# A change to a kernel

A Trainium2 kernel in raw Bass. Each change is traced through the code before it is run; then its result is given, and at the end why.

## The inputs

From the reference program:

~~~python
D_MODEL = 1024
BATCH = 1
SEQ = 256
DEPTH = 2
HEAD_DIM = 64
ROPE_THETA = 10000.0
LN_EPS = 1e-5
A_HEADS = 8
IDX_HEADS = 8
IDX_DIM = 32
DSA_TOPK = 256
DSA_QBLOCK = 128
B_HEADS = 8
B_GROUPS = ((128, 1), (512, 4), (2048, 16))
B_QBLOCK = 128
C_HEADS = 8
MOBA_BLOCK = 256
MOBA_TOPK = 3
MOBA_QCHUNK = 32
N_EXPERTS = 64
N_GROUPS = 8
TOPK_GROUPS = 4
TOP_K = 8
EXPERT_DIM = 256
SHARED_DIM = 256
ROUTED_SCALE = 2.5
ALPHA = (2 * DEPTH) ** 0.25
BETA = (8 * DEPTH) ** -0.25
IN_WIDTHS = (A_HEADS * HEAD_DIM, HEAD_DIM, HEAD_DIM, IDX_HEADS * IDX_DIM, IDX_DIM, IDX_HEADS,
             B_HEADS * HEAD_DIM, B_HEADS * HEAD_DIM, B_HEADS * HEAD_DIM,
             C_HEADS * HEAD_DIM, C_HEADS * HEAD_DIM, C_HEADS * HEAD_DIM,
             D_MODEL, D_MODEL, D_MODEL)
IN_WIDTH = sum(IN_WIDTHS)
kernel_name = 'hybrid_dsa_dilated_moba_moe_block'
F32 = jnp.float32
_drawn_inputs = setup_inputs
def setup_inputs(seed: int = 0) -> dict:
    key = jax.random.key(seed)
    ks = jax.random.split(key, 24)
    D, L = D_MODEL, DEPTH
    nrm = lambda k, shape, s: jax.random.normal(k, shape, F32) * s
    return {
        'x': nrm(ks[0], (BATCH, SEQ, D), 1.0),
        'c': nrm(ks[1], (BATCH, D), 1.0),
        'ada_w': nrm(ks[2], (L, D, 6 * D), 0.1 * D ** -0.5),
        'ada_b': nrm(ks[3], (L, 6 * D), 0.01),
        'w_in': nrm(ks[4], (L, D, IN_WIDTH), D ** -0.5),
        'ik_norm_g': 1.0 + nrm(ks[5], (L, IDX_DIM), 0.02),
        'ik_norm_b': nrm(ks[6], (L, IDX_DIM), 0.02),
        'w_br_a': nrm(ks[7], (L, A_HEADS * HEAD_DIM, D), (A_HEADS * HEAD_DIM) ** -0.5),
        'w_br_b': nrm(ks[8], (L, B_HEADS * HEAD_DIM, D), (B_HEADS * HEAD_DIM) ** -0.5),
        'w_br_c': nrm(ks[9], (L, C_HEADS * HEAD_DIM, D), (C_HEADS * HEAD_DIM) ** -0.5),
        'w_out': nrm(ks[10], (L, D, D), BETA * D ** -0.5),
        'ln1_g': 1.0 + nrm(ks[11], (L, D), 0.02),
        'ln1_b': nrm(ks[12], (L, D), 0.02),
        'w_router': nrm(ks[13], (L, D, N_EXPERTS), D ** -0.5),
        'router_bias': nrm(ks[14], (L, N_EXPERTS), 0.01),
        'w_gate': nrm(ks[15], (L, N_EXPERTS, D, EXPERT_DIM), D ** -0.5),
        'w_up': nrm(ks[16], (L, N_EXPERTS, D, EXPERT_DIM), D ** -0.5),
        'w_down': nrm(ks[17], (L, N_EXPERTS, EXPERT_DIM, D), BETA * EXPERT_DIM ** -0.5),
        'ws_gate': nrm(ks[18], (L, D, SHARED_DIM), D ** -0.5),
        'ws_up': nrm(ks[19], (L, D, SHARED_DIM), D ** -0.5),
        'ws_down': nrm(ks[20], (L, SHARED_DIM, D), BETA * SHARED_DIM ** -0.5),
        'ln2_g': 1.0 + nrm(ks[21], (L, D), 0.02),
        'ln2_b': nrm(ks[22], (L, D), 0.02),
    }
def setup_inputs(seed=0):
    import zlib
    import numpy as np
    out = dict(_drawn_inputs(seed))
    spreads = {}
    factors = {}
    for name, (base, spread) in spreads.items():
        noise = np.random.default_rng([zlib.crc32(name.encode()), seed]).standard_normal(out[name].shape)
        drawn = base * np.exp(spread * noise) if base else spread * noise
        out[name] = __import__('jax').numpy.asarray(drawn.astype(out[name].dtype))
    for name, factor in factors.items():
        out[name] = (out[name] * factor).astype(out[name].dtype)
    return out
~~~

## The kernel

This version passes the check below. Parts that the changes do not touch are left out, as marked.

~~~python
from contextlib import ExitStack
# ... lines 2 to 7 stand in the diff
P = 128
NEG = -1.0e30
SELECTED = -5.0e29
LIMIT = 64
def build(nc, x, cT, ada_w, adaT_b, ada_b, w_in, ik_gb, w_br_a, w_br_b, w_br_c, w_out, ln_gb,
          w_router, router_bias, w_gate, w_up, w_down, ws_gate, ws_up, ws_down,
          ident_c, perm_c, rope_c, ropei_tok_c, mask_c, before_c, slot_c, out):
    L, D, WIN = w_in.shape
    S = x.shape[0]
    E, F = w_gate.shape[1], w_gate.shape[3]
    DH, IH, ID = 64, 8, 32
    KD = D // P
    KF = F // P
    NT = S // P
    SC = 512
# ... lines 23 to 29 left out
    KALL = sum(KEYS)
    A_Q, A_SMALL, B_Q, B_K, B_V, C_Q, C_K, C_V, G_A = 0, 512, 936, 1448, 1960, 2472, 2984, 3496, 4008
# ... lines 32 to 46 stand in the diff
    NP = E // 2
    with ExitStack() as ctx:
        def sb(name, shape, dt=F32):
            return ctx.enter_context(nc.sbuf_tensor(name, shape, dt))
# ... lines 51 to 61 stand in the diff
        ropei_tok = sb("ropei_tok", [P, 2, NT, ID // 2])
        masks = sb("masks", [P, 3, KALL])
# ... lines 64 to 76 stand in the diff
        esum = sb("esum", [P, 4, NT])
        rden = sb("rden", [P, 4, NT])
# ... lines 79 to 90 stand in the diff
        def part(*shape):
# ... lines 92 to 107 left out
        oT = [part(4, S) for _ in range(3)]
# ... lines 109 to 114 left out
        lg = yacc[:].rearrange("p t d -> p (t d)")[:, 0:4 * KALL].rearrange("p (a n) -> p a n", a=4)
        pT = part(2, KALL)
# ... lines 117 to 132 stand in the diff
        ki_done = sb("ki_done", [P, 1])
# ... lines 134 to 143 left out
            (rbias[:].rearrange("p l e -> p (l e)"), router_bias.rearrange("l e -> (l e)").partition_broadcast(P)),
# ... lines 145 to 151 stand in the diff
        wd_free = sem("wd_free")
# ... lines 153 to 156 left out
        acc_ready = sem("acc_ready")
        mod_done = sem("mod_done")
        mod_read = sem("mod_read")
        xT_done = sem("xT_done")
        uT_ready = sem("uT_ready")
# ... lines 162 to 181 left out
        gb_done = sem("gb_done")
        eg_ready = sem("eg_ready")
        merged_done = sem("merged_done")
# ... lines 185 to 187 left out
        norm_done = sem("norm_done")
        router_done = sem("router_done")
# ... lines 190 to 193 left out
        sh_down = sem("sh_down")
# ... lines 195 to 197 left out
        def per_layer(name):
            return [sem(f"{name}{l}") for l in range(L)]
# ... lines 200 to 210 stand in the diff
        pool_chain = sem("pool_chain")
        out_stored = sem("out_stored")
        class Chain:
            def __init__(self, eng, s):
                self.eng, self.s, self.n, self.turn = eng, s, 0, 0
            def __call__(self, ins):
# ... lines 217 to 236 stand in the diff
                    sp.wait_ge(acc_ready, N_ADA * l + j + 1)
                elif kind in rope_at:
# ... lines 239 to 262 stand in the diff
                elif kind in WIN_AT or kind == "gate":
                    c0 = WIN_AT[kind] if kind in WIN_AT else G_A + j * SC
                    w = SMALL if kind == "small" else SC
# ... lines 266 to 274 stand in the diff
                elif kind == "ln":
# ... lines 276 to 287 stand in the diff
                for m, w in enumerate((w_gate, w_up)):
                    sp.dma_start(experts[:, slot, :, m, :],
                                 w[l, bass.ds(e0, 2)].rearrange("e (p k) c -> p e (k c)", k=KD)).then_inc(gu_landed[slot], 16)
                if used is not None:
                    sp.wait_ge(wd_free, used)
# ... lines 293 to 308 stand in the diff
            sp.wait_ge(norm_done, 2 * L)
            sp.dma_start(out.rearrange("(t p) d -> p t d", p=P), xs[:]).then_inc(out_stored, 16)
            sp.wait_ge(out_stored, 16)
        @block.gpsimd
        def _(pool):
# ... lines 314 to 327 left out
        def _(pe):
# ... lines 329 to 336 left out
            def contract(dst, lhs, rhs, n):
# ... lines 338 to 357 stand in the diff
                    pe.wait_ge(rope_done, NROPE * l + r - 1)
# ... lines 359 to 365 stand in the diff
                    for b in range(blocks):
                        if r >= 2:
                            pe.wait_ge(raw_ready, NROPE * l + r - 1)
                        if name == "small" and b == 0:
                            for h in range(2):
                                ins = contract(pb[64 * h:64 * h + 64, r % 2, 0:S], lambda k: w[:, k, 0:DH],
                                               lambda k: uT[:, k, :], KD)
                        else:
# ... lines 374 to 381 stand in the diff
                        for t in range(NT):
# ... lines 383 to 385 left out
                            if g == 0:
                                contract(pb[:, 4 + t, 0:DH], lhs, lambda k: w[:, k, DH:2 * DH], KD)
                                ins = contract(pb[:, 4 + t, DH:DH + ID + IH], lhs, lambda k: w[:, k, 384:384 + ID + IH], KD)
# ... lines 389 to 397 stand in the diff
                pe.wait_ge(kiT_ready, l + 1)
                pe.wait_ge(rope_done, NROPE * (l + 1))
# ... lines 400 to 409 left out
            ORDER = [(br, h) for br in (1, 2, 0) for h in range(8)]
# ... lines 411 to 437 left out
            def attention(l):
                for i in range(HC + 3):
# ... lines 440 to 443 left out
                    if 3 <= i:
# ... lines 445 to 465 stand in the diff
                    for t in range(NT):
# ... lines 467 to 474 stand in the diff
                ins.then_inc(router_done, 1)
# ... lines 476 to 508 left out
            def compact(l):
                for k in range(KD):
                    for t in range(NT):
# ... lines 512 to 525 stand in the diff
                    pe.wait_ge(xg0_ready[l], n)
                    pe.wait_ge(gu_landed[slot], landed)
# ... lines 528 to 534 left out
                def turn(n, read):
# ... lines 536 to 554 stand in the diff
                    pe.wait_ge(hgT_ready[l], n)
                    pe.wait_ge(wd_landed[slot], landed)
# ... lines 557 to 584 left out
            for l in range(L):
                pe.wait_ge(consts_landed, 16 * N_CONSTS)
# ... lines 587 to 596 stand in the diff
                branches(l)
                mix_out(l)
                pe.wait_ge(norm_done, 2 * l + 1)
                transpose_x(2 * l + 1)
                router(l)
                wait_item(pe, l, ("sh_gu", 0))
                w = ring_ap(l, ("sh_gu", 0))
# ... lines 604 to 609 stand in the diff
# ... lines 610 to 615 left out
        def _(act):
            def cp(dst, src):
                return nc.scalar.copy(dst, src)
# ... lines 619 to 622 left out
            def rotary(l, r):
                act.wait_ge(proj_done, NROPE * l + r + 1)
                if r >= 2:
                    act.wait_ge(rope_done, NROPE * l + r - 1)
                cp(raw[:, r % 2, :], pb[:, r % 2, 0:S]).then_inc(raw_ready, 1)
# ... lines 628 to 651 left out
            def all_tokens(l):
                with act.Fori(0, E // 4) as i:
                    for e in range(4):
# ... lines 655 to 657 left out
                        nc.scalar.activation(eh[:], pb[:, 0, :], ACT.Exp, scale=-1.0).then_inc(a_exp[l], 1)
                        if e % 2:
# ... lines 660 to 667 stand in the diff
                def step(i, q, last=False):
                    n = i * 2 + (q + 1)
                    act.wait_ge(gu_free, i * 2 + (NP * l + q + 1))
                    nc.scalar.activation(sig, pb[:, 2, 0:F], ACT.Exp, scale=-1.0).then_inc(sig_ready[l], 1)
                    if not last:
# ... lines 673 to 681 stand in the diff
# ... lines 682 to 685 left out
            for l in range(L):
# ... lines 687 to 710 left out
                for j in range(NGB):
# ... lines 712 to 718 stand in the diff
                act.wait_ge(sh_gu_done, l + 1)
                nc.scalar.activation(eh[:], pb[:, 0, :], ACT.Exp, scale=-1.0).then_inc(sh_exp, 1)
# ... lines 721 to 727 left out
        def _(dve):
# ... lines 729 to 736 left out
            def mod_evacuate(l, j):
                dve.wait_ge(mod_done, N_ADA * l + j + 1)
# ... lines 739 to 776 stand in the diff
            def rotary(l, r):
                q = 2 if r in (5, 6) else 0
                dve.wait_ge(raw_ready, NROPE * l + r + 1)
                if r:
                    dve.wait_ge(rope_done, NROPE * l + r)
                v.tensor_tensor(ropetmp[:, 0, :], raw[:, r % 2, :], rope[:, q, :], ALU.mult)
                dve.wait_ge(perm_done, NROPE * l + r + 1)
                link(v.tensor_tensor(ropetmp[:, 1, :], pb[:, 2 + r % 2, 0:S], rope[:, q + 1, :], ALU.mult))
                v.tensor_tensor(ROPE_DST[r], ropetmp[:, 0, :], ropetmp[:, 1, :], ALU.add).then_inc(rope_done, 1)
            def indexer_keys(l):
                dve.wait_ge(tok_read, NTOK * l + 2)
                for t in range(NT):
                    ins = v.bn_stats(stats[:, t, :], ki_rows[:, t, 0:ID])
                link(ins)
                for t in range(NT):
                    ins = v.bn_aggr(mv[:, t, :], stats[:, t, :])
                link(ins)
                v.tensor_scalar(small[:, 2:4], mv[:, :, 1], EPS, None, ALU.add).then_inc(var_ready, 1)
                dve.wait_ge(rstd_ready, 3 * l + 1)
                kn = ki_tmp
                for t in range(NT):
                    ins = v.tensor_scalar(kn[:, t, :], ki_rows[:, t, 0:ID], mv[:, t, 0:1], small[:, 4 + t:5 + t],
                                          ALU.subtract, ALU.mult)
                link(ins)
                for t in range(NT):
                    ins = v.tensor_tensor(kn[:, t, :], kn[:, t, :], ikgb[:, l, 0, :], ALU.mult)
                link(ins)
                for t in range(NT):
                    ins = v.tensor_tensor(kn[:, t, :], kn[:, t, :], ikgb[:, l, 1, :], ALU.add)
                link(ins)
                H = ID // 2
                x1, x2 = kn[:, :, 0:H], kn[:, :, H:ID]
                v.tensor_tensor(ki_prod[:, 0], x1, ropei_tok[:, 0], ALU.mult)
                v.tensor_tensor(ki_prod[:, 1], x2, ropei_tok[:, 1], ALU.mult)
                v.tensor_tensor(ki_prod[:, 2], x2, ropei_tok[:, 0], ALU.mult)
                link(v.tensor_tensor(ki_prod[:, 3], x1, ropei_tok[:, 1], ALU.mult))
                dst = ki_tok[:, 0:NT * P].rearrange("p (t c i) -> p t c i", t=NT, c=4)
                for c in range(4):
                    v.tensor_tensor(dst[:, :, c, 0:H], ki_prod[:, 0], ki_prod[:, 1], ALU.subtract)
                    ins = v.tensor_tensor(dst[:, :, c, H:ID], ki_prod[:, 2], ki_prod[:, 3], ALU.add)
                link(v.tensor_scalar(wi[:], ki_rows[:, :, ID:ID + IH], float(IH) ** -0.5, None, ALU.mult))
                ins = v.tensor_copy(ki_done[:], wi[:, 0, 0:1])
                ins.then_inc(ki_ready, 1)
# ... lines 820 to 859 left out
            def sigmoid_den(a, link=link):
                link(v.tensor_scalar(a, a, 1.0, None, ALU.add))
                link(v.reciprocal(a, a))
            def merge(l):
# ... lines 864 to 876 stand in the diff
                for t, half in PARTS:
# ... lines 878 to 957 left out
            def all_tokens(l):
# ... lines 959 to 977 left out
                for t, half in PARTS:
                    o = slice(half * 512, half * 512 + 512)
                    ins = v.tensor_tensor(yacc[:, t, o], yacc[:, t, o], g_bc[:, 1, o], ALU.mult)
# ... lines 981 to 989 stand in the diff
# ... lines 990 to 1005 left out
                def step(i, q, turn=0):
# ... lines 1007 to 1010 left out
                    v.tensor_tensor(h_tok, sig, pb[:, 2, F:2 * F], ALU.mult).then_inc(h_tok_ready[l], 1)
                    if turn < NP - 1:
# ... lines 1013 to 1022 stand in the diff
# ... lines 1023 to 1034 left out
                for t, half in PARTS:
                    o = slice(half * 512, half * 512 + 512)
# ... lines 1037 to 1049 stand in the diff
                        logits(l, i)
# ... lines 1051 to 1070 left out
    P, NEG = 128, np.float32(-1.0e30)
    NT = S // P
# ... lines 1073 to 1095 left out
        count = np.zeros(d.shape, np.int64)
# ... lines 1097 to 1103 left out
def kernel(**inputs):
# ... lines 1105 to 1109 left out
    L, D, KD = g["w_in"].shape[0], g["w_in"].shape[1], 8
# ... lines 1111 to 1126 left out
    for name, a in arrays.items():
        a = _np.ascontiguousarray(a)
        given[f"in_{name}"] = a
        args.append(nc.dram_tensor(f"in_{name}", a.shape, _mybir.dt.from_np(a.dtype), kind="ExternalInput").ap())
    args.append(nc.dram_tensor("out_0", g["x"].shape[1:], F32, kind="ExternalOutput").ap())
# ... lines 1132 to 1134 left out
~~~

## The check

Each version is built for the chip and then run in the instruction-level simulator with its race detector on. The run must end, and the outputs must be finite and agree with the reference within bounds. A version can fail by a data race, a semaphore race, a deadlock, NaN or inf, wrong values, a read of memory that it has not written, or a refusal by the build. The simulator fills memory that was never written with NaN and refuses most reads of bytes that still belong to an earlier tile. The race detector takes semaphore waits and drains, with what follows from them, as order. Queue order serves between TensorE's matmuls and transposes, except in the row-tile case below; on another engine it does not order a compute instruction's write after an earlier compute instruction's read, whatever the distance. It also counts as data races, when nothing orders them, two engines on one PSUM bank and 32-partition quadrant, reads included; two matmuls from different row tiles of one tiling mode into one bank and quadrant; and two Pool instructions in which different Q7 cores both read or both write the same 16 partitions, the cores being counted from each operand's start partition. A wait on an engine's compute instruction covers its earlier compute instructions. Most reads of SBUF or PSUM bytes last written under another tensor's name are refused, padding included.

## Change 1, to the kernel above

~~~diff
--- before.py
+++ after.py
@@ -2,6 +2,7 @@
 import concourse.bass as bass
 from concourse import mybir
 F32 = mybir.dt.float32
+F32R = mybir.dt.float32r
 ALU = mybir.AluOpType
 ACT = mybir.ActivationFunctionType
 AX = mybir.AxisListType
@@ -32,15 +33,32 @@
     SMALL = B_Q - A_SMALL
     assert WIN == G_A + 3 * D and D == 1024 and NT == 2 and F == 256
     N_ADA = 6 * D // SC
-    RING = 3
-    items = [("ada", j) for j in range(N_ADA)]
-    items += [("qa", 0), ("small", 0), ("qb", 0), ("kb", 0), ("vb", 0), ("qc", 0), ("kc", 0), ("vc", 0)]
-    for br in range(3):
-        items += [("gate", 2 * br), ("br", br), ("gate", 2 * br + 1)]
-    items += [("wout", 0), ("wout", 1), ("ln", 0), ("sh_gu", 0), ("sh_d", 0), ("ln", 1)]
-    NI = len(items)
-    WAVES = {it: n for n, it in enumerate(items)}
-    DMAS_OF = {"sh_gu": 2, "sh_d": 2, "ln": 2}
+    items = [(0, "ada", j) for j in range(4)]
+    for l in range(L):
+        for n, name in enumerate(("qa", "small", "qb", "kb", "vb", "qc", "kc", "vc")):
+            items += [(l, name, 0), (l, "ada", 4 + n)]
+        for n in range(6):
+            items += [(l, "gate", n), (l, "br", n)]
+            if l < L - 1 and n in (1, 2, 3, 4):
+                items.append((l + 1, "ada", n - 1))
+        items += [(l, "wout", 0), (l, "wout", 1), (l, "ln", 0), (l, "sh_gu", 0), (l, "router", 0), (l, "sh_d", 0),
+                  (l, "ln", 1), (l, "scratch", 0)]
+    UNITS, UNIT = 6, KD * F
+    ONE_UNIT = ("br", "ln", "router", "sh_d", "scratch")
+    N_DMAS = {"sh_gu": 2, "ln": 2, "scratch": 0}
+    start, landed, before_in = {}, {}, {}
+    owner, count, pos = [None] * UNITS, [0] * UNITS, 0
+    for it in items:
+        size = 1 if it[1] in ONE_UNIT else 2
+        if pos + size > UNITS:
+            pos = 0
+        start[it] = pos
+        before_in[it] = {owner[u] for u in range(pos, pos + size)} - {None}
+        for u in range(pos, pos + size):
+            owner[u] = it
+        count[pos] += 16 * N_DMAS.get(it[1], 1)
+        landed[it] = count[pos]
+        pos = (pos + size) % UNITS
     WIN_AT = {"qa": A_Q, "small": A_SMALL, "qb": B_Q, "kb": B_K, "vb": B_V, "qc": C_Q, "kc": C_K, "vc": C_V}
     NROPE, NTOK, NIDX, NGB = 23, 6, NT * IH, 3 * KD
     CAP = 64
@@ -51,11 +69,23 @@
         def sem(name):
             return ctx.enter_context(nc.semaphore(name))
         pb = ctx.enter_context(nc.psum_tensor("pb", [P, 8, 512], F32))
-        ring = sb("ring", [P, RING, KD * SC])
+        ring = sb("ring", [P, UNITS * UNIT])
         experts = sb("experts", [P, 2, 2, 3, KD * F])
         xs = sb("xs", [P, NT, D])
-        uT = sb("uT", [P, KD, S])
-        yacc = sb("yacc", [P, NT, D])
+        with ExitStack() as shared:
+            def fp32(name, shape):
+                return shared.enter_context(nc.sbuf_tensor(name, shape, F32))
+            uT = fp32("uT", [P, KD, S])
+            acc = fp32("acc", [P, 2, SC])
+            yacc = fp32("yacc", [P, NT, D])
+            hbuf = fp32("hbuf", [P, 4 * S])
+            eh = fp32("eh", [P, KF * S])
+            sg = fp32("sg", [P, 2, S])
+        u_half = sb("u_half", [P, 2, NT, KD, P], F32R)
+        y_half = sb("y_half", [P, 2, D], F32R)
+        choose = sb("choose", [P, NT, P], F32R)
+        unchoose = sb("unchoose", [P, 2, S], F32R)
+        weigh = sb("weigh", [P, NT, P])
         ident = sb("ident", [P, P])
         perm = sb("perm", [P, 2, P])
         rope = sb("rope", [P, 4, S])
@@ -64,13 +94,11 @@
         CAUSAL, DILATED, INDEXED = 0, 1, 2
         ones = sb("ones", [P, P])
         g_bc = sb("g_bc", [P, 2, D])
-        modT = sb("modT", [P, 4, KD])
+        modT = sb("modT", [P, L, 4, KD])
         adaT_bias = sb("adaT_bias", [P, L, 4, KD])
         ikgb = sb("ikgb", [P, L, 2, ID])
         rbias = sb("rbias", [P, L, E])
         silu_c = sb("silu_c", [P, 3, KD])
-        acc = sb("acc", [P, 2, SC])
-        sg = sb("sg", [P, 2, S])
         small = sb("small", [P, 64])
         stats = sb("stats", [P, 4, 6])
         negmax = sb("negmax", [P, 4, NT])
@@ -79,12 +107,11 @@
         gates = sb("gates", [P, NT, E])
         rt = sb("rt", [P, 5, NT, E])
         top8 = sb("top8", [P, NT, 8, 8])
-        hbuf = sb("hbuf", [P, 4 * S])
+        gate_of = sb("gate_of", [P, 1])
         before = sb("before", [P, P])
         slots = sb("slots", [P, CAP])
         place = sb("place", [P, NT, E])
         flag = sb("flag", [P, 1], mybir.dt.int32)
-        eh = sb("eh", [P, KF * S])
         powc = sb("powc", [P, 2])
         lend = experts[:, 1].rearrange("p e m n -> p (e m n)")
         at = [0]
@@ -117,16 +144,6 @@
         raw = eh[:].rearrange("p (a n) -> p a n", a=2)
         ropetmp = hbuf[:, 512:1024].rearrange("p (a n) -> p a n", a=2)
         hT = hbuf[:, 0:KF * S].rearrange("p (k n) -> p k n", k=KF)
-        u_tok = uT[:].rearrange("p k n -> p (k n)").rearrange("p (t k c) -> p t k c", t=NT, k=KD)
-        yflat = yacc[:].rearrange("p t d -> p (t d)")
-        xg = yflat[:, 0:D].rearrange("p (k s) -> p k s", k=KD)
-        ysb = yflat[:, D:2 * D]
-        h_tok = hbuf[:, 0:F]
-        hgT = hbuf[:, F:2 * F].rearrange("p (k s) -> p k s", k=KF)
-        choose = hbuf[:, 2 * F:3 * F].rearrange("p (t s) -> p t s", t=NT)
-        weigh = hbuf[:, 3 * F:4 * F].rearrange("p (t s) -> p t s", t=NT)
-        weighT = eh[:].rearrange("p (a n) -> p a n", a=2)
-        sig = sg[:, 0, :]
         ki_rows = sb("ki_rows", [P, NT, ID + IH])
         ki_tmp = sb("ki_tmp", [P, NT, ID])
         ki_prod = sb("ki_prod", [P, 4, NT, ID // 2])
@@ -145,7 +162,7 @@
         ]
         N_CONSTS = len(CONST_LOADS)
         consts_landed = sem("consts_landed")
-        ring_landed = [sem(f"ring_landed{i}") for i in range(RING)]
+        ring_landed = [sem(f"ring_landed{u}") for u in range(UNITS)]
         gu_landed = [sem(f"gu_landed{i}") for i in range(2)]
         wd_landed = [sem(f"wd_landed{i}") for i in range(2)]
         gu_free = sem("gu_free")
@@ -200,11 +217,12 @@
         a_gu, a_exp, a_h, a_down, a_yacc, a_chain = (per_layer(n) for n in (
             "all_gu", "all_exp", "all_h", "all_down", "all_yacc", "all_chain"))
         utok_done, utok_ready = per_layer("utok_done"), per_layer("utok_ready")
+        utok_hi = per_layer("utok_hi")
         choose_ready, weigh_ready = per_layer("choose_ready"), per_layer("weigh_ready")
         xg_done, xg0_ready, xg1_ready = per_layer("xg_done"), per_layer("xg0_ready"), per_layer("xg1_ready")
         sig_ready, h_tok_ready = per_layer("sig_ready"), per_layer("h_tok_ready")
-        turned, hgT_ready, weighT_ready = per_layer("turned"), per_layer("hgT_ready"), per_layer("weighT_ready")
-        y0_done, y0_read, y1_read = per_layer("y0_done"), per_layer("y0_read"), per_layer("y1_read")
+        turned, hgT_ready, unchoose_ready = per_layer("turned"), per_layer("hgT_ready"), per_layer("unchoose_ready")
+        y0_done, y_hi, y_ready = per_layer("y0_done"), per_layer("y_hi"), per_layer("y_ready")
         scattered, c_chain = per_layer("scattered"), per_layer("compact_chain")
         yg_ready = sem("yg_ready")
         dve_chain = sem("dve_chain")
@@ -217,20 +235,23 @@
                 ins.then_inc(self.s, 1)
                 self.n += 1
                 self.eng.wait_ge(self.s, self.turn + self.n)
-        def ring_slot(l, item):
-            return (l * NI + WAVES[item]) % RING
         def ring_ap(l, item):
-            return ring[:, ring_slot(l, item)]
-        def dmas_upto(n_global):
-            return sum(DMAS_OF.get(items[n % NI][0], 1) for n in range(n_global % RING, n_global + 1, RING))
+            o = start[(l,) + item] * UNIT
+            return ring[:, o:o + UNIT * (1 if item[0] in ONE_UNIT else 2)]
         def wait_item(eng, l, item):
-            n = l * NI + WAVES[item]
-            eng.wait_ge(ring_landed[n % RING], 16 * dmas_upto(n))
+            eng.wait_ge(ring_landed[start[(l,) + item]], landed[(l,) + item])
+        def scratch(l):
+            a = ring_ap(l, ("scratch", 0))
+            return (a[:, 0:D].rearrange("p (k s) -> p k s", k=KD),
+                    a[:, D:D + F],
+                    a[:, D + F:D + 2 * F],
+                    a[:, D + 2 * F:D + 3 * F].rearrange("p (k s) -> p k s", k=KF),
+                    weigh)
         block = ctx.enter_context(nc.Block())
         @block.sync
         def _(sp):
-            def used(n):
-                l, (kind, j) = n // NI, items[n % NI]
+            def used(item):
+                l, kind, j = item
                 rope_at = {"qa": 4, "qb": 11, "kb": 15, "qc": 19, "kc": 23}
                 tok_at = {"small": 2, "vb": 4, "vc": 6}
                 if kind == "ada":
@@ -239,24 +260,27 @@
                     sp.wait_ge(proj_done, NROPE * l + rope_at[kind])
                 elif kind in tok_at:
                     sp.wait_ge(tok_done, NTOK * l + tok_at[kind])
-                elif kind == "gate":
+                elif kind in ("gate", "br"):
                     sp.wait_ge(gb_done, NGB * l + 4 * (j + 1))
-                elif kind == "br":
-                    sp.wait_ge(gb_done, NGB * l + KD * (j + 1))
                 elif kind == "wout":
                     sp.wait_ge(y_done, 4 * l + 2 * (j + 1))
                 elif kind == "ln":
                     sp.wait_ge(norm_done, 2 * l + j + 1)
                 elif kind == "sh_gu":
                     sp.wait_ge(sh_gu_done, l + 1)
+                elif kind == "router":
+                    sp.wait_ge(router_done, l + 1)
+                elif kind == "sh_d":
+                    sp.wait_ge(sh_down, l + 1)
                 else:
-                    sp.wait_ge(sh_down, l + 1)
-            def load_item(l, m):
-                n = l * NI + m
-                kind, j = items[m]
-                if n >= RING:
-                    used(n - RING)
-                dst, s = ring[:, n % RING], ring_landed[n % RING]
+                    sp.wait_ge(norm_done, 2 * l + 2)
+            def load_item(item):
+                l, kind, j = item
+                if kind == "scratch":
+                    return
+                for it in sorted(before_in[item], key=items.index):
+                    used(it)
+                dst, s = ring_ap(l, (kind, j)), ring_landed[start[item]]
                 if kind == "ada":
                     sp.dma_start(dst.rearrange("p (k c) -> p k c", k=KD),
                                  ada_w[l, :, j * SC:(j + 1) * SC].rearrange("(p k) c -> p k c", k=KD)).then_inc(s, 16)
@@ -266,9 +290,9 @@
                     sp.dma_start(dst.rearrange("p (k c) -> p k c", k=KD)[:, :, 0:w],
                                  w_in[l, :, c0:c0 + w].rearrange("(p k) c -> p k c", k=KD)).then_inc(s, 16)
                 elif kind == "br":
-                    w = (w_br_a, w_br_b, w_br_c)[j]
+                    w, c0 = (w_br_a, w_br_b, w_br_c)[j // 2], (j % 2) * SC
                     sp.dma_start(dst.rearrange("p (b c) -> p b c", b=4),
-                                 w[l].rearrange("(b p) c -> p b c", p=P)).then_inc(s, 16)
+                                 w[l, :, c0:c0 + SC].rearrange("(b p) c -> p b c", p=P)).then_inc(s, 16)
                 elif kind == "wout":
                     sp.dma_start(dst.rearrange("p (k c) -> p k c", k=KD),
                                  w_out[l, :, j * SC:(j + 1) * SC].rearrange("(k p) c -> p k c", p=P)).then_inc(s, 16)
@@ -276,12 +300,12 @@
                     for m in range(2):
                         sp.dma_start(dst[:, m * D:(m + 1) * D], ln_gb[l, j, m].partition_broadcast(P)).then_inc(s, 16)
                 elif kind == "sh_gu":
-                    sp.dma_start(dst[:, 0:KD * F], ws_gate[l].rearrange("(p k) c -> p (k c)", k=KD)).then_inc(s, 16)
-                    sp.dma_start(dst[:, KD * F:2 * KD * F], ws_up[l].rearrange("(p k) c -> p (k c)", k=KD)).then_inc(s, 16)
+                    for m, w in enumerate((ws_gate, ws_up)):
+                        sp.dma_start(dst[:, m * UNIT:(m + 1) * UNIT], w[l].rearrange("(p k) c -> p (k c)", k=KD)).then_inc(s, 16)
+                elif kind == "sh_d":
+                    sp.dma_start(dst, ws_down[l].rearrange("(p k) c -> p (k c)", k=KF)).then_inc(s, 16)
                 else:
-                    sp.dma_start(dst[:, 0:KF * D], ws_down[l].rearrange("(p k) c -> p (k c)", k=KF)).then_inc(s, 16)
-                    sp.dma_start(dst[:, KF * D:KF * D + KD * E],
-                                 w_router[l].rearrange("(p k) c -> p (k c)", k=KD)).then_inc(s, 16)
+                    sp.dma_start(dst[:, 0:KD * E], w_router[l].rearrange("(p k) c -> p (k c)", k=KD)).then_inc(s, 16)
             def load_pair(l, slot, e0, used=None):
                 if used is not None:
                     sp.wait_ge(gu_free, used)
@@ -293,16 +317,21 @@
                 sp.dma_start(experts[:, slot, :, 2, :],
                              w_down[l, bass.ds(e0, 2)].rearrange("e (p k) c -> p e (k c)", k=KF)).then_inc(wd_landed[slot], 16)
             EARLY = 2
+            at = 0
             for l in range(L):
-                for m in range(EARLY if l else 0, NI):
-                    load_item(l, m)
-                    if items[m] == ("vc", 0):
+                end = items.index((l, "scratch", 0))
+                while at < end:
+                    load_item(items[at])
+                    if items[at] == (l, "ada", 10):
                         load_pair(l, 0, 0, NP * l if l else None)
+                    at += 1
+                at += 1
                 sp.wait_ge(y_done, 4 * (l + 1))
                 load_pair(l, 1, 2)
                 if l < L - 1:
-                    for m in range(EARLY):
-                        load_item(l + 1, m)
+                    for _ in range(EARLY):
+                        load_item(items[at])
+                        at += 1
                 with sp.Fori(1, NP // 2) as i:
                     for slot in range(2):
                         load_pair(l, slot, i * 4 + 2 * slot, i * 2 + (NP * l + slot - 1))
@@ -338,20 +367,20 @@
                 for k in range(n):
                     ins = mm(dst, lhs(k), rhs(k), start=(k == 0), stop=(k == n - 1))
                 return ins
-            def modulation(l):
-                for j in range(N_ADA):
-                    pe.wait_ge(acc_ready, N_ADA * l + j + 1)
-                    if j >= 2:
-                        pe.wait_ge(mod_read, N_ADA * l + j - 1)
-                    if j // 2 in (2, 5):
-                        ins = mm(pb[:, 5 + j % 2, :], ones[:], acc[:, j % 2, :], start=True, stop=True)
-                    else:
-                        q = (0, 1, None, 2, 3)[j // 2]
-                        h = 64 * (j % 2)
-                        for k in range(KD):
-                            ins = mm(pb[h:h + 64, 7, q * KD + k:q * KD + k + 1], acc[:, j % 2, k::KD], ones[:, 0:1],
-                                     start=True, stop=True)
-                    ins.then_inc(mod_done, 1)
+            def modulation(l, j):
+                a = N_ADA * l + j
+                pe.wait_ge(acc_ready, a + 1)
+                if a >= 2:
+                    pe.wait_ge(mod_read, a if j in (5, 11) else a - 1)
+                if j // 2 in (2, 5):
+                    ins = mm(pb[:, 6, :], ones[:], acc[:, j % 2, :], start=True, stop=True)
+                else:
+                    q = (0, 1, None, 2, 3)[j // 2]
+                    h = 64 * (j % 2)
+                    for k in range(KD):
+                        ins = mm(pb[h:h + 64, 7, q * KD + k:q * KD + k + 1], acc[:, j % 2, k::KD], ones[:, 0:1],
+                                 start=True, stop=True)
+                ins.then_inc(mod_done, 1)
             def rotate_half(r, l):
                 pe.wait_ge(raw_ready, NROPE * l + r + 1)
                 if r >= 2:
@@ -359,7 +388,7 @@
                 mm(pb[:, 2 + r % 2, 0:S], perm[:, 1 if r in (5, 6) else 0, :], raw[:, r % 2, :], start=True, stop=True)\
                     .then_inc(perm_done, 1)
             def projections(l):
-                r = 0
+                r = turned_upto = 0
                 for name, blocks in (("qa", 4), ("small", 3), ("qb", 4), ("kb", 4), ("vb", 0), ("qc", 4), ("kc", 4), ("vc", 0)):
                     wait_item(pe, l, (name, 0))
                     w = ring_ap(l, (name, 0)).rearrange("p (k c) -> p k c", k=KD)
@@ -374,8 +403,9 @@
                             c0 = b * P if name != "small" else 2 * DH + (b - 1) * P
                             ins = contract(pb[:, r % 2, 0:S], lambda k: w[:, k, c0:c0 + P], lambda k: uT[:, k, :], KD)
                         ins.then_inc(proj_done, 1)
-                        if r:
+                        if turned_upto < r:
                             rotate_half(r - 1, l)
+                            turned_upto = r
                         r += 1
                     if name in ("small", "vb", "vc"):
                         g = ("small", "vb", "vc").index(name)
@@ -389,9 +419,14 @@
                             else:
                                 ins = contract(pb[:, 4 + t, :], lhs, lambda k: w[:, k, :], KD)
                             ins.then_inc(tok_done, 1)
-                rotate_half(r - 1, l)
+                            if turned_upto < r:
+                                rotate_half(r - 1, l)
+                                turned_upto = r
+                    for j in {"small": (4,), "qb": (5,), "kb": (6,), "vb": (7,), "qc": (8,), "kc": (9,), "vc": (10, 11)}.get(name, ()):
+                        modulation(l, j)
             def indexer(l):
                 pe.wait_ge(ki_ready, l + 1)
+                pe.wait_ge(mod_read, N_ADA * (l + 1))
                 for t in range(NT):
                     ins = nc.tensor.transpose(pb[:, 6, t * P:(t + 1) * P], ki_tok[:, t * P:(t + 1) * P], ident[:])
                 ins.then_inc(kiT_done, 1)
@@ -445,21 +480,23 @@
                         values(l, i - 3)
             def branches(l):
                 pe.wait_ge(o_read, HC // 2 * (l + 1))
-                for br in range(3):
-                    wait_item(pe, l, ("br", br))
-                    wb = ring_ap(l, ("br", br)).rearrange("p (b c) -> p b c", b=4)
-                    for k in range(KD):
-                        j = br * KD + k
-                        if k % 4 == 0:
-                            wait_item(pe, l, ("gate", 2 * br + k // 4))
-                        wg = ring_ap(l, ("gate", 2 * br + k // 4)).rearrange("p (k c) -> p k c", k=KD)
-                        if j >= 2:
-                            pe.wait_ge(merged_done, NGB * l + j - 1)
-                        contract(pb[:, 2 + j % 2, 0:S], lambda b: wb[:, b, k * P:(k + 1) * P], lambda b: oT[br][:, b, :], 4)
-                        contract(pb[:, j % 2, 0:S], lambda q: wg[:, q, (k % 4) * P:(k % 4 + 1) * P],
-                                 lambda q: uT[:, q, :], KD).then_inc(gb_done, 1)
+                for j in range(NGB):
+                    br, k, n = j // KD, j % KD, j // 4
+                    if j % 4 == 0:
+                        wait_item(pe, l, ("gate", n))
+                        wait_item(pe, l, ("br", n))
+                        wg = ring_ap(l, ("gate", n)).rearrange("p (k c) -> p k c", k=KD)
+                        wb = ring_ap(l, ("br", n)).rearrange("p (b c) -> p b c", b=4)
+                    if j >= 2:
+                        pe.wait_ge(merged_done, NGB * l + j - 1)
+                    c = slice((k % 4) * P, (k % 4 + 1) * P)
+                    contract(pb[:, 2 + j % 2, 0:S], lambda b: wb[:, b, c], lambda b: oT[br][:, b, :], 4)
+                    contract(pb[:, j % 2, 0:S], lambda q: wg[:, q, c], lambda q: uT[:, q, :], KD).then_inc(gb_done, 1)
+                    if l < L - 1 and j in (9, 14, 19, 23):
+                        modulation(l + 1, (9, 14, 19, 23).index(j))
             def mix_out(l):
                 pe.wait_ge(merged_done, NGB * (l + 1))
+                pe.wait_ge(mod_read, min(N_ADA * (l + 1) + 4, N_ADA * L))
                 for half in range(2):
                     wait_item(pe, l, ("wout", half))
                     w = ring_ap(l, ("wout", half)).rearrange("p (k c) -> p k c", k=KD)
@@ -467,8 +504,8 @@
                         contract(pb[:, 4 + 2 * half + t, :], lambda k: mergedT[:, k, t * P:(t + 1) * P],
                                  lambda k: w[:, k, :], KD).then_inc(y_done, 1)
             def router(l):
-                wait_item(pe, l, ("sh_d", 0))
-                w = ring_ap(l, ("sh_d", 0))[:, KF * D:KF * D + KD * E].rearrange("p (k c) -> p k c", k=KD)
+                wait_item(pe, l, ("router", 0))
+                w = ring_ap(l, ("router", 0))[:, 0:KD * E].rearrange("p (k c) -> p k c", k=KD)
                 pe.wait_ge(uT_ready, 2 * KD * (l + 1))
                 for t in range(NT):
                     ins = contract(pb[:, 2, t * E:(t + 1) * E], lambda k: uT[:, k, t * P:(t + 1) * P], lambda k: w[:, k, :], KD)
@@ -512,14 +549,15 @@
                         o = (k % 4) * P
                         ins = nc.tensor.transpose(pb[:, 2 * t + k // 4, o:o + P], uT[:, k, t * P:(t + 1) * P], ident[:])
                 ins.then_inc(utok_done[l], 1)
-                pe.wait_ge(utok_ready[l], 2)
+                pe.wait_ge(utok_ready[l], NT)
+                xg, _, h_tok, hgT, weigh = scratch(l)
                 def gather(n, read):
                     pe.wait_ge(choose_ready[l], n)
                     for k in range(KD):
                         if read is not None and k % 4 == 0:
-                            pe.wait_ge((y0_read, y1_read)[k // 4][l], read)
-                        ins = contract(pb[:, k // 4, (k % 4) * P:(k % 4 + 1) * P], lambda t: u_tok[:, t, k, :],
-                                       lambda t: choose[:, t, :], NT)
+                            pe.wait_ge(y_ready[l], read * 2 - 1 + k // 4)
+                        ins = contract(pb[:, k // 4, (k % 4) * P:(k % 4 + 1) * P], lambda n: u_half[:, n % 2, n // 2, k, :],
+                                       lambda n: choose[:, n // 2, :], 2 * NT)
                         if k % 4 == 3:
                             ins.then_inc(xg_done[l], 1)
                 def up(n, slot, landed):
@@ -536,19 +574,21 @@
                     pe.wait_ge(h_tok_ready[l], n)
                     pe.wait_ge(weigh_ready[l], n)
                     if read is not None:
-                        pe.wait_ge(weighT_ready[l], read)
+                        pe.wait_ge(unchoose_ready[l], read)
                     for k in range(KF):
                         nc.tensor.transpose(pb[:, 3, k * P:(k + 1) * P], h_tok[:, k::KF], ident[:])
                     for t in range(NT):
                         ins = nc.tensor.transpose(pb[:, 3, S + t * P:S + (t + 1) * P], weigh[:, t, :], ident[:])
                     ins.then_inc(turned[l], 1)
                 def scatter(n, parity, last=False):
-                    pe.wait_ge(weighT_ready[l], n)
+                    pe.wait_ge(unchoose_ready[l], n)
                     for half in range(2):
-                        pe.wait_ge((y0_read, y1_read)[half][l], n)
+                        pe.wait_ge(y_ready[l], n * 2 - 1 + half)
                         for t in range(NT):
-                            ins = mm(pb[:, 4 + 2 * half + t, :], weighT[:, parity, t * P:(t + 1) * P],
-                                     ysb[:, half * 512:(half + 1) * 512], start=False, stop=True, skip_group_check=True)
+                            for part in range(2):
+                                ins = mm(pb[:, 4 + 2 * half + t, :], unchoose[:, parity, t * P:(t + 1) * P],
+                                         y_half[:, part, half * 512:(half + 1) * 512], start=False, stop=True,
+                                         skip_group_check=True)
                     if last:
                         ins.then_inc(scattered[l], 1)
                 def down_pair(n, slot, landed, bank_read):
@@ -587,10 +627,11 @@
                 pe.wait_ge(ones_ready, 1)
                 if l:
                     pe.wait_ge(norm_done, 2 * l)
-                modulation(l)
+                if l == 0:
+                    for j in range(4):
+                        modulation(0, j)
                 transpose_x(2 * l)
                 pe.wait_ge(uT_ready, KD * (2 * l + 1))
-                pe.wait_ge(mod_read, N_ADA * (l + 1))
                 projections(l)
                 indexer(l)
                 attention(l)
@@ -604,6 +645,7 @@
                 gate_up(w[:, 0:KD * F].rearrange("p (k c) -> p k c", k=KD),
                         w[:, KD * F:2 * KD * F].rearrange("p (k c) -> p k c", k=KD), sh_gu_done)
                 pe.wait_ge(sh_h, l + 1)
+                wait_item(pe, l, ("sh_d", 0))
                 down(ring_ap(l, ("sh_d", 0))[:, 0:KF * D].rearrange("p (k c) -> p k c", k=KF), sh_down)
                 places(l)
                 pe.wait_ge(flag_ready, l + 1)
@@ -660,8 +702,11 @@
                             act.wait_ge(a_down[l], i * 4 + (e + 1))
                             act.sem_inc(wd_free, 1)
             def compact(l):
+                xg, sig, _, hgT, _ = scratch(l)
                 act.wait_ge(utok_done[l], 1)
-                cp(u_tok[:, 0].rearrange("p k c -> p (k c)"), pb[:, 0:2, :].rearrange("p b n -> p (b n)")).then_inc(utok_ready[l], 1)
+                for t in range(NT):
+                    cp(u_half[:, 0, t].rearrange("p k c -> p (k c)"), pb[:, 2 * t:2 * t + 2, :].rearrange("p b n -> p (b n)"))\
+                        .then_inc(utok_hi[l], 1)
                 def gathered(n):
                     act.wait_ge(xg_done[l], n * 2 - 1)
                     cp(xg[:, 0:4, :].rearrange("p k s -> p (k s)"), pb[:, 0, :]).then_inc(xg0_ready[l], 1)
@@ -673,9 +718,12 @@
                         gathered(n + 1)
                     act.wait_ge(turned[l], n)
                     cp(hgT.rearrange("p k s -> p (k s)"), pb[:, 3, 0:F]).then_inc(hgT_ready[l], 1)
-                    cp(weighT[:, q % 2, :], pb[:, 3, F:2 * F]).then_inc(weighT_ready[l], 1)
-                    act.wait_ge(y0_done[l], n)
-                    cp(ysb[:, 0:512], pb[:, 0, :]).then_inc(y0_read[l], 1)
+                    for half in range(2):
+                        act.wait_ge(*((wd_free, i * 2 + (NP * l + q + 1)) if half else (y0_done[l], n)))
+                        if not half:
+                            act.wait_ge(unchoose_ready[l], n)
+                        nc.scalar.mul(y_half[:, 0, half * 512:(half + 1) * 512], pb[:, half, :], gate_of[:, 0:1])\
+                            .then_inc(y_hi[l], 1)
                 gathered(1)
                 step(0, 0)
                 with act.Fori(0, (NP - 4) // 2) as i:
@@ -712,7 +760,7 @@
                     act.wait_ge(gb_done, NGB * l + j + 1)
                     if j >= 2:
                         act.wait_ge(merged_done, NGB * l + j - 1)
-                    nc.scalar.activation(sg[:, j % 2, :], pb[:, j % 2, 0:S], ACT.Exp, scale=-1.0).then_inc(eg_ready, 1)
+                    nc.scalar.activation(sg[:, j % 2, :], pb[:, j % 2, 0:S], ACT.Sigmoid).then_inc(eg_ready, 1)
                 act.wait_ge(router_done, l + 1)
                 nc.scalar.activation(rt[:, 0, :, :], pb[:, 2, 0:NT * E].rearrange("p (t e) -> p t e", t=NT), ACT.Exp,
                                      scale=-1.0).then_inc(er_ready, 1)
@@ -739,38 +787,33 @@
                 piece, half = j // 2, j % 2
                 if piece in (2, 5):
                     q = (piece - 2) // 3
-                    if piece == 2 and half == 0:
+                    if j == 4:
                         dve.wait_ge(gbias_landed, 32 * (l + 1))
                     a = g_bc[:, q, half * SC:(half + 1) * SC]
-                    v.scalar_tensor_tensor(a, pb[:, 5 + half, :], 1.0, a, ALU.add, ALU.add).then_inc(mod_read, 1)
+                    v.scalar_tensor_tensor(a, pb[:, 6, :], 1.0, a, ALU.add, ALU.add).then_inc(mod_read, 1)
                 else:
                     q = (0, 1, None, 2, 3)[piece]
                     h = slice(64 * half, 64 * half + 64)
-                    v.scalar_tensor_tensor(modT[h, q, :], pb[h, 7, q * KD:(q + 1) * KD], float(q % 2),
+                    v.scalar_tensor_tensor(modT[h, l, q, :], pb[h, 7, q * KD:(q + 1) * KD], float(q % 2),
                                            adaT_bias[h, l, q, :], ALU.add, ALU.add).then_inc(mod_read, 1)
-            def modulation(l):
-                for j in range(N_ADA):
-                    wait_item(dve, l, ("ada", j))
-                    w = ring_ap(l, ("ada", j)).rearrange("p (k c) -> p k c", k=KD)
-                    if j >= 2:
-                        dve.wait_ge(mod_done, N_ADA * l + j - 1)
-                    a = acc[:, j % 2, :]
-                    link(v.tensor_scalar(a, w[:, 0, :], silu_c[:, 1, 0:1], None, ALU.mult))
-                    for k in range(1, KD):
-                        ins = v.scalar_tensor_tensor(a, w[:, k, :], silu_c[:, 1, k:k + 1], a, ALU.mult, ALU.add)
-                        if k < KD - 1:
-                            link(ins)
-                    ins.then_inc(acc_ready, 1)
-                    if j:
-                        mod_evacuate(l, j - 1)
-                mod_evacuate(l, N_ADA - 1)
-                dve.wait_ge(mod_read, N_ADA * (l + 1))
+            def modulation(l, j):
+                wait_item(dve, l, ("ada", j))
+                w = ring_ap(l, ("ada", j)).rearrange("p (k c) -> p k c", k=KD)
+                if N_ADA * l + j >= 2:
+                    dve.wait_ge(mod_done, N_ADA * l + j - 1)
+                a = acc[:, j % 2, :]
+                link(v.tensor_scalar(a, w[:, 0, :], silu_c[:, 1, 0:1], None, ALU.mult))
+                for k in range(1, KD):
+                    ins = v.scalar_tensor_tensor(a, w[:, k, :], silu_c[:, 1, k:k + 1], a, ALU.mult, ALU.add)
+                    if k < KD - 1:
+                        link(ins)
+                ins.then_inc(acc_ready, 1)
             def modulate(n):
                 for k in range(KD):
                     dve.wait_ge(xT_done, KD // 2 * n + k // 2 + 1)
                     q = 2 * (n % 2)
-                    v.tensor_scalar(uT[:, k, :], pb[:, k // 2, (k % 2) * S:(k % 2 + 1) * S], modT[:, q + 1, k:k + 1],
-                                    modT[:, q, k:k + 1], ALU.mult, ALU.add).then_inc(uT_ready, 1)
+                    v.tensor_scalar(uT[:, k, :], pb[:, k // 2, (k % 2) * S:(k % 2 + 1) * S], modT[:, n // 2, q + 1, k:k + 1],
+                                    modT[:, n // 2, q, k:k + 1], ALU.mult, ALU.add).then_inc(uT_ready, 1)
             ROPE_DST = [qT[0][:, b, :] for b in range(4)] + [kT[0][:, 0, :]] + [qiT[:, b, :] for b in range(2)]
             for br in (1, 2):
                 ROPE_DST += [qT[br][:, b, :] for b in range(4)] + [kT[br][:, b, :] for b in range(4)]
@@ -864,13 +907,19 @@
                 for j in range(NGB):
                     dve.wait_ge(eg_ready, NGB * l + j + 1)
                     a = sg[:, j % 2, :]
-                    sigmoid_den(a)
                     m = mergedT[:, j % KD, :]
                     if j < KD:
                         v.tensor_tensor(m, a, pb[:, 2 + j % 2, 0:S], ALU.mult).then_inc(merged_done, 1)
                     else:
                         link(v.tensor_tensor(a, a, pb[:, 2 + j % 2, 0:S], ALU.mult))
                         v.tensor_tensor(m, m, a, ALU.add).then_inc(merged_done, 1)
+                    if l < L - 1 and j in (7, 12, 17, 22):
+                        n = (7, 12, 17, 22).index(j)
+                        modulation(l + 1, n)
+                        if n:
+                            mod_evacuate(l + 1, n - 1)
+                if l < L - 1:
+                    mod_evacuate(l + 1, 3)
                 dve.wait_ge(merged_done, NGB * (l + 1))
             PARTS = [(t, half) for half in range(2) for t in range(NT)]
             def norm(n, weighted=False):
@@ -981,9 +1030,12 @@
                 ins.then_inc(yg_ready, 1)
             def compact(l):
                 link = Chain(dve, c_chain[l])
-                dve.wait_ge(utok_done[l], 1)
-                v.tensor_copy(u_tok[:, 1].rearrange("p k c -> p (k c)"), pb[:, 2:4, :].rearrange("p b n -> p (b n)"))\
-                    .then_inc(utok_ready[l], 1)
+                xg, sig, h_tok, _, weigh = scratch(l)
+                for t in range(NT):
+                    dve.wait_ge(utok_hi[l], t + 1)
+                    v.tensor_tensor(u_half[:, 1, t].rearrange("p k c -> p (k c)"),
+                                    pb[:, 2 * t:2 * t + 2, :].rearrange("p b n -> p (b n)"),
+                                    u_half[:, 0, t].bitcast(F32).rearrange("p k c -> p (k c)"), ALU.subtract).then_inc(utok_ready[l], 1)
                 def choice(e0, gathered):
                     if gathered is not None:
                         dve.wait_ge(xg_done[l], gathered)
@@ -1013,10 +1065,16 @@
                         gathered(n + 1)
                     if turn < NP - 2:
                         choice(e0 + 4, None)
+                    dve.wait_ge(hgT_ready[l], n)
+                    v.tensor_reduce(gate_of[:], pb[:, 3, F:2 * F], AX.X, ALU.add)
+                    v.tensor_scalar(unchoose[:, q % 2, :], pb[:, 3, F:2 * F], 0.0, None, ALU.is_gt).then_inc(unchoose_ready[l], 1)
                     if turn < NP - 1:
                         weights(e0 + 2, n)
-                    dve.wait_ge(wd_free, i * 2 + (NP * l + q + 1))
-                    v.tensor_copy(ysb[:, 512:1024], pb[:, 1, :]).then_inc(y1_read[l], 1)
+                    for half in range(2):
+                        dve.wait_ge(y_hi[l], i * 4 + (2 * q + half + 1))
+                        o = slice(half * 512, (half + 1) * 512)
+                        v.scalar_tensor_tensor(y_half[:, 1, o], pb[:, half, :], gate_of[:, 0:1], y_half[:, 0, o].bitcast(F32),
+                                               ALU.mult, ALU.subtract).then_inc(y_ready[l], 1)
                 choice(0, None)
                 weights(0, None)
                 gathered(1)
@@ -1037,13 +1095,25 @@
                     ins = v.tensor_tensor(yacc[:, t, o], pb[:, 4 + 2 * half + t, :], g_bc[:, 1, o], ALU.mult)
                 ins.then_inc(yg_ready, 1)
             for l in range(L):
-                modulation(l)
+                if l == 0:
+                    for j in range(4):
+                        modulation(0, j)
+                        if j:
+                            mod_evacuate(0, j - 1)
+                    mod_evacuate(0, 3)
+                    dve.wait_ge(mod_read, 4)
                 modulate(2 * l)
-                for r in range(7):
-                    rotary(l, r)
-                indexer_keys(l)
-                for r in range(7, NROPE):
-                    rotary(l, r)
+                r = 0
+                for n, (blocks, evacuated) in enumerate(((4, ()), (3, (4,)), (4, (5,)), (4, (6,)), (0, (7,)), (4, (8,)), (4, (9,)),
+                                                         (0, (10, 11)))):
+                    for _ in range(blocks):
+                        rotary(l, r)
+                        r += 1
+                    modulation(l, 4 + n)
+                    if n == 1:
+                        indexer_keys(l)
+                    for j in evacuated:
+                        mod_evacuate(l, j)
                 indexer(l)
                 for i in range(HC + 1):
                     if i < HC:
~~~

### Trace

1. Hunks in order.
 - F32R is added. The three-slot ring becomes six 8 KiB units (48 KiB as before), with an item list whose "ada" items are spread out, and `start`, `landed`, `before_in` tables.
 - uT, acc, yacc, hbuf, eh, sg move into a closed inner `ExitStack`, followed by u_half, y_half, choose, unchoose, weigh. modT gains a layer axis, and gate_of is new.
 - The yflat, u_tok, xg, ysb, hgT views go; `scratch(l)` takes their place in a ring unit.
 - Semaphores: ring_landed per unit, utok_hi, unchoose_ready, y_hi, y_ready.
 - SP: `used`, `load_item` and the early loads are rewritten.
 - PE: modulation goes one j at a time (banks 6, 7); branches run by j; router has its own item; gather and scatter use F32R halves.
 - ACT: u_half high part, y_half high part, Sigmoid for the gates.
 - DVE: modulation is interleaved; low halves, gate_of and unchoose are produced.

2. Space and aliasing. The shared stack holds uT 8, acc 4, yacc 8, hbuf 4, eh 2, sg 2 = 28 KiB. The followers are u_half 2·2·8·128·4 = 16, y_half 8, choose 1, unchoose 2, weigh 1 = 28 KiB. If the freed space is handed out again, u_half lies on uT, acc and half of yacc; y_half on the rest of yacc and hbuf; choose on eh; unchoose on eh and sg; weigh on sg. Net growth is then tiny.
Is uT overwritten while still read? ACT writes u_half[:,0] after `act.wait_ge(utok_done[l], 1)`, which sits on the last transpose of uT, so that closes. DVE writes the low half after utok_hi, hence after PE has passed the shared expert. Old readers of eh and sg on DVE lie before sh_h, which PE waits for, so they are covered through that chain.

3. Modulation in layer 0 projections. j=4 goes to bank 6 with mod_read ≥ 3. j=5 waits `mod_read, a`, that is 5, so j=4's evacuation has ended before bank 6 is rewritten. j=6 to 9 use bank 7 with 64-row halves; j waits for j-2's evacuation in its own half. j=11 waits for mod_read 11, so j=10 is out. DVE does modulation 11, then evacuations 10 and 11, while PE runs 10 then 11: j=10 needs acc_ready 11, already posted. No cycle here.

4. Ring positions by hand, layer 0 (unit numbers).
 - ada0 0-1, ada1 2-3, ada2 4-5, ada3 0-1, qa 2-3, ada4 4-5, small 0-1, ada5 2-3, qb 4-5, ada6 0-1, kb 2-3, ada7 4-5, vb 0-1, ada8 2-3, qc 4-5, ada9 0-1, kc 2-3, ada10 4-5, vc 0-1, ada11 2-3.
 - gate0 4-5, br0 0, gate1 1-2, br1 3, ada(1,0) 4-5, gate2 0-1, br2 2, ada(1,1) 3-4. pos is 5, so gate3 wraps to 0-1; br3 2, ada(1,2) 3-4, gate4 0-1, br4 2, ada(1,3) 3-4, gate5 0-1, br5 2.
 - wout0 3-4; wout1 wraps to 0-1; ln0 2, sh_gu 3-4, router 5, sh_d 0, ln1 1, scratch 2; pos = 3.

5. Can SP stall during the merge? ada(1,1) replaces br1 and ada(1,0): gb_done 8 and acc_ready 13. The latter comes from DVE after j=7, needing only gate1. ada(1,2) needs acc_ready 14, after DVE's j=12; that needs gate3 and br3, which are loaded earlier in the list. ada(1,3) needs acc_ready 15, after j=17, with gate4 already issued. wout0 needs acc_ready 16, after j=22, with gate5 issued. PE at j=9 needs acc_ready 13 and merged_done 8. All are satisfiable.

6. The early loads. After y_done 4 and `load_pair(l, 1, 2)`, SP runs `for _ in range(EARLY): load_item(items[at])` with EARLY = 2, before `with sp.Fori(1, NP // 2)`. `at` has stepped past scratch, so the two items are (1, qa, 0) and (1, ada, 4).
qa takes 3-4. Its earlier owner is sh_gu of layer 0: sh_gu_done ≥ 1, reachable.
ada4: pos is 5 and 5+2 > 6, so it wraps to 0-1. `before_in` is {(0, sh_d, 0), (0, ln, 1)}.

7. What does `load_item` wait for on ada4? `for it in sorted(before_in[item], key=items.index): used(it)` gives sh_down ≥ 1, then for ln1 `sp.wait_ge(norm_done, 2 * l + j + 1)` with l=0, j=1: norm_done ≥ 2.
norm_done counts one per norm: PE waits `2 * l + 1` before the second transpose_x, and SP waits `2 * L` before storing the output. So value 2 is the norm that ends layer 0.

8. Can that norm come without SP moving on? It takes the sum over all 64 experts. At this point SP has issued `load_pair(0, 0, 0)` and `load_pair(0, 1, 2)`: experts 0 to 3 only. Pairs 2 to 31 are issued in the Fori after the stuck wait. PE needs gu_landed and wd_landed for every pair, whichever of compact and all_tokens the flag picks, so it stops at the third pair. SP waits for the norm, the norm for PE, PE for SP. In the former code the two early loads replaced sh_gu and sh_d, waits that end before the experts do; the reordering now brings ln1 in.

9. Does something break earlier? The first two compact steps can run. gate_of: tensor_reduce precedes the unchoose write that posts unchoose_ready; ACT waits for it, and DVE reads gate_of after y_hi. Bank 3: DVE reads after hgT_ready, so ACT's read is over; PE rewrites it after unchoose_ready. Banks 0 and 1: DVE reads each half after y_hi, and gather waits for y_ready. Parts of up and the step order on PE are left out, so y_half reuse on the second step is not settled. scratch(0) is unit 2, last held by ln0, read in the first norm.

10. Operand legality: gather takes u_half and choose, both F32R; scatter takes unchoose and y_half, both F32R. Each DVE instruction has one PSUM tensor, as the Trainium skill's PSUM page allows. No refusal is seen.

11. Weighing: the cycle of step 8 is fixed by the static positions and met on every schedule in layer 0. An unseen race in the first two pairs is merely possible. Forecast: the kernel hangs, with SP at norm_done ≥ 2 and PE waiting for the third expert pair.

Verdict before the run: it deadlocks (chance of passing: 4 in 100).

### Result

The version deadlocked.

~~~text
DeadlockException: Deadlock detected!
simulate(): machine quiescent with 43 timeline(s) still parked — deadlock:
  core 0 I-152: parked on SemWait { wait: SyncWait { sync_type: semaphore, id: 148, ant_name: Some("norm_done"), wait_mode: sem_ge_imm, wait_value: Some(2), wait_reg: None }, receive_overhead_ns: 0 }
  core 0 I-2030: parked on SemWait { wait: SyncWait { sync_type: semaphore, id: 107, ant_name: Some("gu_landed0"), wait_mode: sem_ge_reg, wait_value: None, wait_reg: Some("PE_tmp_2027") }, receive_overhead_ns: 29 }
  core 0 I-321: parked on SemWait { wait: SyncWait { sync_type: semaphore, id: 146, ant_name: Some("var_ready"), wait_mode: sem_ge_imm, wait_value: Some(3), wait_reg: None }, receive_overhead_ns: 35 }
[cut]
~~~

## Trying a fix

Steps 6 to 8 found this fault. I-152 is SP's wait for norm_done 2, made for (1, ada, 4); I-2030 is PE on gu_landed0, which only SP's later loop raises. I-321, var_ready 3, is likely GpSimd at that same norm. EARLY must stop before ada4.

~~~diff
--- before.py
+++ after.py
@@ -317,5 +317,5 @@
                 sp.dma_start(experts[:, slot, :, 2, :],
                              w_down[l, bass.ds(e0, 2)].rearrange("e (p k) c -> p e (k c)", k=KF)).then_inc(wd_landed[slot], 16)
-            EARLY = 2
+            EARLY = 1
             at = 0
             for l in range(L):
~~~

Only (1, qa, 0) stays early; it replaces sh_gu in units 3-4 and waits for sh_gu_done 1. SP then issues every expert pair, and ada4 follows the loop through `at`. Recounted, layer 1 starts ada4 at 0, small at 2, ada5 at 4, then repeats layer 0's three-item rotation without a cycle; its ln1 waits only for norm_done 3. Order in the left-out compact steps, chiefly reuse of y_half, remains the main risk. Chance of passing: 77 in 100.

The patched version passed the check.

The run confirms the cure, in the simulator and not on a chip. The early load of (1, ada, 4) is given up; qa's stays. "which only SP's later loop raises" is false: `load_pair(l, 0, 0, NP * l if l else None)` raises it first. "EARLY must stop before ada4" is too strong, since a packing that keeps ada 4 off the units of ln 1 and scratch, which both wait for norm_done 2, would also do. The y_half order rests partly on left-out lines.

## Why change 1 failed

SP is one stream, and a wait ahead of the Fori cannot depend on a load inside it. The rule is in the code: `used` stands before the `dma_start` it guards. Before the change, the three-slot ring gave the two early items the slots of sh_gu and sh_d, both used up before the experts, and left ln 1's slot for a load after the Fori. A chip would hang too.

The trace in hindsight. The forecast was right, for the right cause: steps 6 to 8 decided it. Recounting the units, the 28 KiB on each side and the old ring's early loads (replacing sh_gu and sh_d) agrees. Three phrases are false. The first is in step 5, "needing only gate1"; DVE's `wait_item(dve, l, ("ada", j))` also needs (1, ada, 0) landed, and PE needs br 1. Both are issued earlier, so its conclusion stands. In step 1, `scratch(l)` does not take the place of u_tok and ysb: it returns xg, sig, h_tok, hgT and weigh, while u_half and y_half replace those two. In step 3, "in its own half" holds for j=8 and 9 only: for j=6 and 7, j-2 is 4 and 5, which use bank 6. Neither bears on the deadlock. Steps 7 and 8 rest on left-out norm and expert lines; the message supports them. The stop at the third pair is likely, since the register's value is not printed. Step 9 left y_half reuse open; the deadlock did not settle it, and the patched version keeps those lines and passes.

To carry over. When a weight ring is repacked, recompute which items each prefetched item displaces, wraps included, and check that none of their release waits depends on loads the same queue issues later.
